# Conditioning vector's silu row built on the TensorE instead of loaded, one VectorE path for all first modulation columns, and a reordered opening schedule with retuned pacing

A Trainium2 kernel in Tile, reviewed for correctness before it was run.

## The reference

~~~python
import math
import jax, jax.numpy as jnp
from jax import lax
import numpy as np
D_MODEL = 1024
BATCH = 1
SEQ = 512
DEPTH = 1
CHUNK = 64
D_MIX = D_MODEL
D_A = D_MIX // 2
D_B = D_MIX - D_A
H_A = 8
DH_A = D_A // H_A
H_B = 8
DH_B = D_B // H_B
SGU_BLOCK = 128
Q_BLOCK = 128
D_FF = 2816
N_SUB = 3
OFF_Z_A = 0
OFF_Q = 2 * D_A
OFF_K = OFF_Q + D_B
OFF_V = OFF_K + D_B
OFF_F = OFF_V + D_B
N_IN = OFF_F + H_B
EPS = 1e-6
NEG_INF = -1e30
kernel_name = 'hybrid_sgu_fox_macaron_block'
def rms_norm(x, g):
    xf = x.astype(jnp.float32)
    y = xf * lax.rsqrt(jnp.mean(xf * xf, axis=-1, keepdims=True) + EPS)
    return (y * g.astype(jnp.float32)).astype(x.dtype)
def layer_norm(x, g, b):
    xf = x.astype(jnp.float32)
    mu = jnp.mean(xf, axis=-1, keepdims=True)
    xc = xf - mu
    y = xc * lax.rsqrt(jnp.mean(xc * xc, axis=-1, keepdims=True) + EPS)
    return (y * g.astype(jnp.float32) + b.astype(jnp.float32)).astype(x.dtype)
def modulate(x, g_pre, shift, scale):
    return rms_norm(x, g_pre) * (1 + scale[:, None, :]) + shift[:, None, :]
def swiglu(h, w_gate, w_up, w_down):
    return (jax.nn.silu(h @ w_gate) * (h @ w_up)) @ w_down
def spatial_gating(z, ln_g, ln_b, w_s, b_s):
    b_, s_, _ = z.shape
    z = jax.nn.gelu(z)
    u, v = z[..., :D_A], z[..., D_A:]
    v = layer_norm(v, ln_g, ln_b)
    v = v.reshape(b_, s_ // SGU_BLOCK, SGU_BLOCK, H_A, DH_A)
    pos = jnp.arange(SGU_BLOCK)
    mask = (pos[None, :] // CHUNK) <= (pos[:, None] // CHUNK)
    w = jnp.where(mask[None], w_s, jnp.zeros((), w_s.dtype))
    gate = jnp.einsum('hij,bnjhc->bnihc', w, v) + b_s.T[None, None, :, :, None]
    return u * gate.reshape(b_, s_, D_A)
def forgetting_attention(q, k, v, log_f):
    s_ = q.shape[2]
    cum = jnp.cumsum(log_f, axis=-1)
    scale = DH_B ** -0.5
    outs = []
    for blk in range(s_ // Q_BLOCK):
        q0 = blk * Q_BLOCK
        q1 = q0 + Q_BLOCK
        logits = jnp.einsum('bhqd,bhkd->bhqk', q[:, :, q0:q1], k[:, :, :q1]).astype(jnp.float32) * scale
        logits = logits + cum[:, :, q0:q1, None] - cum[:, :, None, :q1]
        qpos = q0 + jnp.arange(Q_BLOCK)
        kpos = jnp.arange(q1)
        logits = jnp.where(kpos[None, :] <= qpos[:, None], logits, NEG_INF)
        p = jax.nn.softmax(logits, axis=-1).astype(v.dtype)
        outs.append(jnp.einsum('bhqk,bhkd->bhqd', p, v[:, :, :q1]))
    return jnp.concatenate(outs, axis=2)
def hybrid_mixer(h, w_in, sgu_ln_g, sgu_ln_b, sgu_w, sgu_b, fox_b_f, gnorm_a_g, gnorm_b_g, w_out):
    b_, s_, _ = h.shape
    proj = h @ w_in
    y_a = spatial_gating(proj[..., OFF_Z_A:OFF_Q], sgu_ln_g, sgu_ln_b, sgu_w, sgu_b)
    def heads(t):
        return t.reshape(b_, s_, H_B, DH_B).transpose(0, 2, 1, 3)
    q = heads(proj[..., OFF_Q:OFF_K])
    k = heads(proj[..., OFF_K:OFF_V])
    v = heads(proj[..., OFF_V:OFF_F])
    log_f = jax.nn.log_sigmoid(proj[..., OFF_F:N_IN].astype(jnp.float32)
                               + fox_b_f.astype(jnp.float32)).transpose(0, 2, 1)
    y_b = forgetting_attention(q, k, v, log_f).transpose(0, 2, 1, 3).reshape(b_, s_, D_B)
    y = jnp.concatenate([rms_norm(y_a, gnorm_a_g), rms_norm(y_b, gnorm_b_g)], axis=-1)
    return y @ w_out
def setup_inputs(seed: int = 0) -> dict:
    key = jax.random.key(seed)
    ks = jax.random.split(key, 20)
    f32 = jnp.float32
    n = lambda k, shape, s: jax.random.normal(k, shape, f32) * s
    return {
        'x': n(ks[0], (BATCH, SEQ, D_MODEL), 1.0),
        'c': n(ks[1], (BATCH, D_MODEL), 1.0),
        'w_ada': n(ks[2], (DEPTH, D_MODEL, N_SUB * 3 * D_MODEL), 0.1 * D_MODEL ** -0.5),
        'b_ada': n(ks[3], (DEPTH, N_SUB * 3 * D_MODEL), 0.01),
        'norm_pre_g': 1.0 + n(ks[4], (DEPTH, N_SUB, D_MODEL), 0.02),
        'norm_post_g': 1.0 + n(ks[5], (DEPTH, N_SUB, D_MODEL), 0.02),
        'ffn_w_gate': n(ks[6], (DEPTH, 2, D_MODEL, D_FF), D_MODEL ** -0.5),
        'ffn_w_up': n(ks[7], (DEPTH, 2, D_MODEL, D_FF), D_MODEL ** -0.5),
        'ffn_w_down': n(ks[8], (DEPTH, 2, D_FF, D_MODEL), D_FF ** -0.5),
        'w_in': n(ks[9], (DEPTH, D_MODEL, N_IN), D_MODEL ** -0.5),
        'sgu_ln_g': 1.0 + n(ks[10], (DEPTH, D_A), 0.02),
        'sgu_ln_b': n(ks[11], (DEPTH, D_A), 0.02),
        'sgu_w': n(ks[12], (DEPTH, H_A, SGU_BLOCK, SGU_BLOCK), SGU_BLOCK ** -0.5),
        'sgu_b': 1.0 + n(ks[13], (DEPTH, H_A, SGU_BLOCK), 0.02),
        'fox_b_f': 2.0 + n(ks[14], (DEPTH, H_B), 0.5),
        'gnorm_a_g': 1.0 + n(ks[15], (DEPTH, D_A), 0.02),
        'gnorm_b_g': 1.0 + n(ks[16], (DEPTH, D_B), 0.02),
        'w_out': n(ks[17], (DEPTH, D_MIX, D_MODEL), D_MIX ** -0.5),
    }
def reference(x, c, w_ada, b_ada, norm_pre_g, norm_post_g, ffn_w_gate, ffn_w_up, ffn_w_down,
              w_in, sgu_ln_g, sgu_ln_b, sgu_w, sgu_b, fox_b_f, gnorm_a_g, gnorm_b_g, w_out):
    b_ = x.shape[0]
    for l in range(DEPTH):
        mod = (jax.nn.silu(c) @ w_ada[l] + b_ada[l]).reshape(b_, N_SUB, 3, D_MODEL)
        shift, scale, gate = mod[:, :, 0], mod[:, :, 1], mod[:, :, 2]
        h = modulate(x, norm_pre_g[l, 0], shift[:, 0], scale[:, 0])
        h = swiglu(h, ffn_w_gate[l, 0], ffn_w_up[l, 0], ffn_w_down[l, 0])
        x = x + 0.5 * (1 + gate[:, 0, None, :]) * rms_norm(h, norm_post_g[l, 0])
        h = modulate(x, norm_pre_g[l, 1], shift[:, 1], scale[:, 1])
        h = hybrid_mixer(h, w_in[l], sgu_ln_g[l], sgu_ln_b[l], sgu_w[l], sgu_b[l], fox_b_f[l],
                         gnorm_a_g[l], gnorm_b_g[l], w_out[l])
        x = x + (1 + gate[:, 1, None, :]) * rms_norm(h, norm_post_g[l, 1])
        h = modulate(x, norm_pre_g[l, 2], shift[:, 2], scale[:, 2])
        h = swiglu(h, ffn_w_gate[l, 1], ffn_w_up[l, 1], ffn_w_down[l, 1])
        x = x + 0.5 * (1 + gate[:, 2, None, :]) * rms_norm(h, norm_post_g[l, 2])
    return x
_first_inputs = setup_inputs
def setup_inputs(seed=0):
    import zlib
    import numpy as np
    out = dict(_first_inputs(seed))
    spreads = {}
    factors = {'norm_post_g': 2.973,
     'sgu_ln_g': 8.0,
     'sgu_ln_b': 8.0,
     'sgu_b': 7.465,
     'gnorm_a_g': 5.815,
     'gnorm_b_g': 5.674}
    for name, (base, spread) in spreads.items():
        noise = np.random.default_rng([zlib.crc32(name.encode()), seed]).standard_normal(out[name].shape)
        drawn = base * np.exp(spread * noise) if base else spread * noise
        out[name] = __import__('jax').numpy.asarray(drawn.astype(out[name].dtype))
    for name, factor in factors.items():
        out[name] = (out[name] * factor).astype(out[name].dtype)
    return out
_narrow_inputs = setup_inputs
def setup_inputs(seed=0):
    out = dict(_narrow_inputs(seed))
    wider = {'sgu_ln_g': 6.95, 'sgu_ln_b': 6.8, 'sgu_b': 6.5, 'gnorm_a_g': 4.9, 'gnorm_b_g': 4.91}
    for name, times in wider.items():
        mean = out[name].mean()
        out[name] = (mean + times * (out[name] - mean)).astype(out[name].dtype)
    return out
_drawn_inputs = setup_inputs
def setup_inputs(seed=0):
    import zlib
    import numpy as np
    out = dict(_drawn_inputs(seed))
    spreads = {}
    factors = {}
    for name, (base, spread) in spreads.items():
        noise = np.random.default_rng([zlib.crc32(name.encode()), seed]).standard_normal(out[name].shape)
        drawn = base * np.exp(spread * noise) if base else spread * noise
        out[name] = __import__('jax').numpy.asarray(drawn.astype(out[name].dtype))
    for name, factor in factors.items():
        out[name] = (out[name] * factor).astype(out[name].dtype)
    return out
~~~

## The kernel before

This version passed the check below.

Parts that the change does not touch are left out, as marked.

~~~python
from contextlib import ExitStack
import numpy as np
import concourse.bass as bass
import concourse.tile as tile
from concourse import mybir
from concourse._compat import with_exitstack
F32 = mybir.dt.float32
F32R = mybir.dt.float32r
BF16 = mybir.dt.bfloat16
I32 = mybir.dt.int32
AF = mybir.ActivationFunctionType
ALU = mybir.AluOpType
AX = mybir.AxisListType
P = 128
D = 1024
KT = D // P
T = 512
TT = T // P
HT = T // 2
FF = 2816
NF = FF // P
GROUPS = (range(0, 7), range(7, 14), range(14, 22))
NH = 8
DH = 64
NVF = NH * (DH + 1)
EPS = 1e-6
AHEAD = 2
MM = 1 / 2400
FILL_SCORES = (
    1.3, 0, 0.9, 0.9, 0.7, 0.9, 0.8, 0, 0, 1.7, 1.9, 0, 0, 0.7, 1.4, 0.2, 1.9, 0.3, 0.5, 0.2, 0.6,
    0.7, 0, 1.1, 0.4, 0.4, 0, 0, 0.4, 1.6, 0.7, 0.7, 0.4, 1, 0.7,
)
FILL_TURNS = (
    1.3, 0.3, 0.9, 1.4, 2.1, 2.5, 1, 1.6, 1.5, 0.4, 0.8, 0.6, 0.9, 1.1, 0.5, 1.5, 0.4, 1.2, 0.2,
    1.2, 1.4, 1.7, 1.4, 0.4, 9, 0.4, 0.4, 0, 0.7, 1.3, 0.7, 0.5, 0.7, 0.7, 0.7,
)
PACE = {
    "col00": True, "column_rstd0": 0.05, "column_rstd1": 0.75, "column_rstd2": 0.9, "do_vf0": 2.9, "finish001": 1.41,
    "finish011": 3.14, "finish100": 3.9, "finish110": 2.5, "finish111": 0.05, "finish200": 3.0, "finish210": 0.05,
    "finish211": 0.45, "modulate010": 0.3, "modulate020": 0.2, "modulate021": 2.1, "mw12": 0.05, "mw3": 2.0,
    "mw4": 1.2, "mwe0": "gpsimd", "mwe1": "vector", "mwe3": "vector", "mwe5": "gpsimd", "mwe6": "transfer",
    "norm_b00": 1.0, "norm_b01": 1.0, "norm_b11": 2.35, "norm_b20": 2.1, "norm_b21": 2.1, "nwe20": "gpsimd",
    "nwh00": 1.6, "nwh10": 2.0, "nwh11": 2.0, "nwh20": 0.05, "nwh21": 0.35, "nwh30": 0.62, "nwh31": 2.3, "nwl00": 0.8,
    "nwl01": 1.3, "nwl11": 1.0, "nwl20": 3.2, "nwl30": 4.7, "pf0": 1.2, "qke21": "vector", "sbe21": False,
    "sbe30": False, "second_weights0": 4.7, "spatial_norm0": 1.3, "spatial_norm2": 0.05, "ssd007": False,
    "ssd013": False, "ssd016": False, "sse103": False, "sse105": False, "sse113": True, "sso5": False, "sso7": False,
    "ssp4": False, "ssp5": False, "ssp7": False, "values00": 0.25, "values10": 0.05, "values20": 0.5, "wait00": 1.0,
    "wait10": 2.0, "wait11": 4.4, "wbe01": "gpsimd", "wo_weights0": 5.95, "wo_weights1": 4.1, "woe1": "gpsimd",
    "woe3": "gpsimd", "woe5": "gpsimd", "woe7": "gpsimd", "z00": 0.8, "z11": 0.8,
}
def pace(name, usual):
    return PACE.get(name, usual)
BY_PE = (0, 1)
START = """
    q0 m0 W0 q1 q2 m1 C q3 W1 m2 r +0 k12 h0.0 t0 v0.0 x0 h0.1 y0 v0.1 c +1 k12 G0.0 U0.0 t1 x1 h1.0 v1.0 y1 g0.0 u0.0
    h1.1 v1.1 W2 m3 G0.1 U0.1 g0.1 u0.1 G1.0 g1.0 G1.1 g1.1 +2 t2 x2 y2 U1.0 u1.0 U1.1 u1.1 m4 h2.0 h2.1 +3 t3 x3 v2.0 y3
    G0.2 g0.2 U0.2 u0.2 G1.2 g1.2 U1.2 u1.2 m5 v2.1 G0.3 g0.3 U0.3 u0.3 +4 t4 x4 y4 G1.3 g1.3 U1.3 u1.3
    G2.0 g2.0 G2.1 g2.1 G2.2 g2.2 G2.3 g2.3 m6 U2.0 u2.0 U2.1 u2.1 U2.2 u2.2 U2.3 u2.3 +5 t5 x5 y5
    G0.4 g0.4 U0.4 u0.4 G1.4 g1.4 U1.4 u1.4 G2.4 g2.4 U2.4 u2.4 m7 +6 t6 x6 y6
    G0.5 g0.5 U0.5 u0.5 G1.5 g1.5 U1.5 u1.5 G2.5 g2.5 U2.5 u2.5 +7 t7 x7 y7 W3
    G0.6 g0.6 U0.6 u0.6 G1.6 g1.6 U1.6 u1.6 G2.6 g2.6 U2.6 u2.6
    G0.7 g0.7 U0.7 u0.7 G1.7 g1.7 U1.7 u1.7 G2.7 g2.7 U2.7 u2.7 W4
"""
WSLOT = 1040
GSLOT = 1024
HALVES = (slice(0, HT), slice(HT, T))
ALL = slice(0, T)
C_GPRE, C_GPOST, C_BADA, C_C, C_GA, C_GB, C_BS = 0, 24, 48, 120, 128, 132, 136
NCOL = 144
@with_exitstack
def kernel_body(ctx: ExitStack, tc: tile.TileContext, a: dict, out: bass.AP):
    nc = tc.nc
    PSUM = bass.MemoryType.PSUM
    cst = ctx.enter_context(tc.tile_pool(name="cst", bufs=1))
    xp = ctx.enter_context(tc.tile_pool(name="xp", bufs=4))
    hp_ = ctx.enter_context(tc.tile_pool(name="hp", bufs=8))
    yp_ = ctx.enter_context(tc.tile_pool(name="yp", bufs=4))
    wp = ctx.enter_context(tc.tile_pool(name="wp", bufs=8))
    rp = ctx.enter_context(tc.tile_pool(name="rp", bufs=2))
    t2p = ctx.enter_context(tc.tile_pool(name="t2p", bufs=4))
    c1p = ctx.enter_context(tc.tile_pool(name="c1p", bufs=1))
    smp = ctx.enter_context(tc.tile_pool(name="smp", bufs=2))
    ps_mm = ctx.enter_context(tc.tile_pool(name="ps_mm", bufs=6, space=PSUM))
    ps_ax = ctx.enter_context(tc.tile_pool(name="ps_ax", bufs=2, space=PSUM))
    def xtile(shape, dt, name):
        return xp.tile(shape, dt, tag="x", name=name)
    def htile(shape, dt, name):
        return hp_.tile(shape, dt, tag="h", name=name)
    def ytl(shape, dt, name):
        return yp_.tile(shape, dt, tag="y", name=name)
    def wtile(shape, dt, name):
        return wp.tile(shape, dt, tag="w", name=name)
    def t2(name, dt=F32):
        return t2p.tile([P, T], dt, tag="t2", name=name)
    def c1(name, dt=F32):
        return c1p.tile([P, HT], dt, tag="c1", name=name, bufs=5)
    def psmm(name):
        return ps_mm.tile([P, T], F32, tag="mm", name=name)
    def psax(name):
        return ps_ax.tile([P, T], F32, tag="ax", name=name)
    cols = cst.tile([P, NCOL], F32, name="cols")
    nc.sync.dma_start(cols, a["cols"])
    k128 = cst.tile([P, 2 * P], F32, name="k128")
    nc.sync.dma_start(k128, a["k128"])
    ident, ones_d = (k128[:, i * P : (i + 1) * P] for i in range(2))
    eps_col = cst.tile([P, 1], F32, name="eps_col")
    nc.vector.memset(eps_col, EPS)
    x = []
    for k in range(KT):
        xk = cst.tile([P, T], F32, name=f"x{k}", tag=f"x{k}")
        nc.sync.dma_start(xk, a["xT"][:, k, :])
        x.append(xk)
    one_col = cst.tile([P, 1], F32, name="one_col")
# ... lines 114 to 119 left out
    def tick(us):
        for th in list(side):
            th[1] += us
            while th[1] > 0:
# ... lines 124 to 133 left out
    loads = []
    def expect(src, width):
        loads.append((src, width))
    arrived = []
    def load_next(parts=1):
        if loads:
            src, width = loads.pop(0)
            raw = rp.tile([P, 2 * WSLOT], F32, tag="raw", name="raw")
            for i in range(parts):
                c = slice(i * width // parts, (i + 1) * width // parts)
                nc.sync.dma_start(raw[:, c], src[:, c])
            arrived.append(raw)
    class Pair:
        def __init__(self, n):
            self.n, self.raw, self.u, self.done = n, arrived.pop(0), [None, None], 0
        def hi(self, j, alloc=None):
            w = [P, 2, WSLOT] if alloc is None else [P, 2, D]
            self.u[j] = (alloc or wtile)(w, F32R, "wu")
            nc.scalar.copy(self.u[j][:, 0, : self.n], self.raw[:, j * self.n : (j + 1) * self.n])
        def lo(self, j, how="vector"):
            u, n = self.u[j], self.n
            raw, hi = self.raw[:, j * n : (j + 1) * n], u[:, 0, :n].bitcast(F32)
            if how == "transfer":
                nc.scalar.activation(u[:, 1, :n], hi, AF.Copy, scale=-1.0)
                nc.gpsimd.dma_start(u[:, 1, :n], raw, accum_op=ALU.add)
            else:
                (nc.vector if how == "vector" else nc.gpsimd).tensor_sub(u[:, 1, :n], raw, hi)
            self.done += 1
            if self.done == 2:
# ... lines 163 to 169 left out
    def mm3(ps, lh, ll, rh, rl, start, stop):
        nc.tensor.matmul(ps, lhsT=lh, rhs=rh, start=start, stop=False)
        nc.tensor.matmul(ps, lhsT=lh, rhs=rl, start=False, stop=False)
        nc.tensor.matmul(ps, lhsT=ll, rhs=rh, start=False, stop=stop)
        return 3 * ps.shape[-1] * MM
    def rsqrt_col(dst, ms, shape, tag, scale=1.0):
        m, w, q, r = (smp.tile(shape, F32, tag=f"{tag}{i}", name=f"rs{i}") for i in range(4))
# ... lines 177 to 186 left out
    def rsqrt_row(ms, scale=1.0, load=0.0):
        r = c1p.tile([P, HT], F32, tag="rstd", name="rstd", bufs=2)
# ... lines 189 to 195 left out
    class SumSq:
        def __init__(self):
            self.sum = c1p.tile([P, HT], F32, tag="ssum", name="ssum", bufs=2)
            self.first, self.kept = True, None
        def flush(self):
            if self.kept is not None:
                nc.vector.tensor_add(self.sum, self.sum, self.kept)
                self.kept = None
        def add(self, src, name):
            if self.first:
                nc.scalar.activation(self.sum, src, AF.Square)
                self.first = False
                return
            sq = c1("sq")
            nc.scalar.activation(sq, src, AF.Square)
            self.flush()
            if pace(name, True):
                self.kept = sq
            else:
                nc.gpsimd.tensor_add(self.sum, self.sum, sq)
        @property
        def acc(self):
            self.flush()
            return self.sum
    sc = cst.tile([P, KT], F32, name="sc")
    nc.scalar.activation(sc, cols[:, C_C : C_C + KT], AF.Silu)
    mod = cst.tile([P, 9 * KT], F32, name="mod")
    G1 = [cst.tile([P, KT], F32, name=f"G1_{i}") for i in range(3)]
    G2 = [cst.tile([P, KT], F32, name=f"G2_{i}") for i in range(3)]
    crow = cst.tile([P, D], F32, name="crow")
    msum = cst.tile([P, 9 * KT], F32, name="msum")
    def mod_load(kt):
        raws = []
        for j in range(2):
            if kt in BY_PE:
                raw, src = htile([P, KT, P], F32, "mraw0"), a["w_ada_k"][j, BY_PE.index(kt)].rearrange("p (k n) -> p k n", n=P)
            else:
                raw, src = htile([P, D], F32, "mraw0"), a["w_ada"][j, kt]
            nc.sync.dma_start(raw, src)
            raws.append(raw)
        return raws
    def mod_column(j, kt, raw):
        nc.vector.scalar_tensor_tensor(raw, raw, 1.0, crow, op0=ALU.mult, op1=ALU.mult,
                                       accum_out=msum[:, j * KT + kt : j * KT + kt + 1])
    def mod_first(kt, raws):
        both = lambda c: c[:, : 2 * KT].rearrange("p (j k) -> p j k", j=2)[:, :, kt]
        if kt in BY_PE:
            ps = psax("ps_mod")
            for j in range(2):
                for k in range(KT):
                    nc.tensor.matmul(ps[:, j : j + 1], lhsT=raws[j][:, k], rhs=sc[:, k : k + 1], start=j + k == 0, stop=j == 1 and k == KT - 1)
            src = ps[:, :2]
        else:
            for j in range(2):
                mod_column(j, kt, raws[j])
            src = both(msum)
        nc.vector.tensor_add(both(mod), src, both(cols[:, C_BADA : C_BADA + 9 * KT]))
        mod_scale(0, slice(kt, kt + 1))
    def mod_load_late(j, kt, spare):
        raw = htile([P, D], F32, "mrawh") if spare else rp.tile([P, D], F32, tag="mraw", name="mraw", bufs=1)
        nc.sync.dma_start(raw, a["w_ada"][j, kt])
        return j, kt, raw
    def mod_finish(j):
        js = slice(j * KT, (j + 1) * KT)
        nc.vector.tensor_add(mod[:, js], msum[:, js], cols[:, C_BADA + js.start : C_BADA + js.stop])
        if j % 3 == 2:
            mod_gate(j // 3)
        elif j % 3 == 1:
            mod_scale(j // 3, slice(0, KT))
    def mod_scale(i, ks):
        j = (3 * i + 1) * KT
        nc.vector.scalar_tensor_tensor(
            G1[i][:, ks], mod[:, j + ks.start : j + ks.stop], 1.0, cols[:, C_GPRE + i * KT + ks.start : C_GPRE + i * KT + ks.stop],
            op0=ALU.add, op1=ALU.mult)
    def mod_gate(i):
        j = (3 * i + 2) * KT
        nc.vector.scalar_tensor_tensor(
            G2[i], mod[:, j : j + KT], 1.0, cols[:, C_GPOST + i * KT : C_GPOST + (i + 1) * KT], op0=ALU.add, op1=ALU.mult)
        if i != 1:
            nc.vector.tensor_scalar(G2[i], G2[i], 0.5, None, op0=ALU.mult)
    def warm(func):
        nc.scalar.activation(smp.tile([P, 1], F32, tag="warm", name="warm"), eps_col, func)
    xm = [None] * KT
    def shift(i, k):
        return mod[:, 3 * i * KT + k : 3 * i * KT + k + 1]
    def row_rstd(ssum, scale=1.0, load=0.0):
        ps = psax("ps_stat")
        nc.tensor.matmul(ps[:, :HT], lhsT=ones_d, rhs=ssum, start=True, stop=True)
        yield pace("row_rstd0", 0.5)
        return (yield from rsqrt_row(ps[:, :HT], scale, load))
    def column_rstd(ssum, scale=1.0, copy=False):
        ps = psax("ps_stat")
        ms, pr = ps[:, HT : HT + 2], ps[:, :HT]
        for j in range(2):
            nc.tensor.matmul(ms[:, j : j + 1], lhsT=ssum[:, j * P : (j + 1) * P], rhs=one_col, start=j == 0, stop=j == 1)
        yield pace("column_rstd0", 0.5)
        r = smp.tile([P, 2], F32, tag="cr", name="cr")
        rsqrt_col(r, ms, [P, 2], "crs", scale / D)
        yield pace("column_rstd1", 2.0)
        for j in range(2):
            nc.tensor.matmul(pr[:, j * P : (j + 1) * P], lhsT=r[:, j : j + 1].broadcast_to([P, P]), rhs=ident, start=j == 0, stop=j == 1)
        yield pace("column_rstd2", 0.3)
        if copy:
            rs = c1p.tile([P, HT], F32, tag="rstd", name="rstd", bufs=2)
            nc.scalar.copy(rs, pr)
            return rs
        return pr
    def finish(i, cs, ysl, ss):
# ... lines 304 to 308 left out
        for k in range(KT + 1):
            if k < KT:
                z[k] = c1("z")
                nc.vector.scalar_tensor_tensor(z[k], ysl(k, cs), G2[i][:, k : k + 1], r, op0=ALU.mult, op1=ALU.mult)
            if k:
                xs = x[k - 1][:, cs]
# ... lines 315 to 318 left out
        if pace(f"col{i}{cs.start // HT}", i == 1):
            r = yield from column_rstd(ss2.acc, copy=pace(f"colc{i}{cs.start // HT}", False))
        else:
            r = yield from row_rstd(ss2.acc)
# ... lines 323 to 328 left out
    def modulate(i, cs, rstd):
        t = [None] * KT
        for k in range(KT + 2):
            if k < KT:
                if cs.start == 0 and k % 2 == 0:
                    xmt = xtile([P, 2, 2, T], F32R, f"xm{k}")
                    xm[k], xm[k + 1] = xmt[:, 0], xmt[:, 1]
                t[k] = c1("xt")
                nc.vector.scalar_tensor_tensor(t[k], x[k][:, cs], G1[i][:, k : k + 1], rstd, op0=ALU.mult, op1=ALU.mult)
                nc.scalar.activation(xm[k][:, 0, cs], t[k], AF.Identity, bias=shift(i, k))
            if k >= 2:
# ... lines 340 to 343 left out
    def finish_last(cs, ysl, ypair, ss):
# ... lines 345 to 347 left out
        for k in (0, 4, 2, 6):
            eng = nc.gpsimd if k == 2 else nc.vector
            ks = (k, k + 1)
            for e in ks:
                eng.tensor_mul(ysl(e, cs), ysl(e, cs), r)
            for e in ks:
                eng.tensor_add(ysl(e, cs), ysl(e, cs), x[e][:, cs])
                if k == KT - 2:
                    nc.sync.dma_start(out[:, e, cs], ysl(e, cs))
            if k < KT - 2:
                nc.sync.dma_start(out[:, k : k + 2, cs], ypair(k, cs))
            yield pace("finish_last2", 1.6)
    def ffn(s, i, nskew, begun, units, behind, hook, half_done):
# ... lines 361 to 366 left out
        def gate_up(fs, cs, th=None):
            n = cs.stop - cs.start
            if i:
                hook(fs)
            ps = {f: (psmm("pg"), psmm("pu")) for f in fs}
            runs = [(f, e) for f in fs for e in range(2)]
            for ks in [(k,) for k in range(KT)] if th else [range(KT)]:
# ... lines 374 to 382 left out
                if th:
                    tick(len(runs) * w)
            return ps
        def activate(f, ps, cs, mods=None):
            pg, pu = ps
            n = cs.stop - cs.start
            if h[f] is None:
                h[f] = htile([P, 2, T], F32R, f"h{f}")
            sg = t2("sg")[:, :n]
            nc.scalar.activation(sg, pg[:, :n], AF.Silu)
            nc.vector.tensor_mul(sg, sg, pu[:, :n])
            nc.scalar.copy(h[f][:, 0, cs], sg)
            if mods:
                mods()
# ... lines 397 to 402 left out
        if begun:
            ahead()
            between(0, True)
        for g, fs in enumerate(GROUPS):
            fs = list(fs)
            sk = fs[:nskew] if g == 0 else []
            for c, cs in enumerate(HALVES if sk else ()):
                waiting = []
                for j, f in enumerate(sk):
                    if j % 2 == 0 and j == 0:
                        ps = gate_up([f, f + 1], cs, behind[c])
                        finish_side(behind[c])
                    elif j > 1:
                        ps = gate_up([f], cs)
                    else:
                        continue
                    ready, waiting = waiting, list(ps.items())
                    for e, pp in ready if not c else ready + waiting:
                        activate(e, pp, cs)
# ... lines 422 to 426 left out
                for e, pp in waiting:
                    activate(e, pp, cs)
            for f in fs[len(sk):]:
                more = lambda: between(2 if g < 2 else 1, g < 2)
                if f in begun:
# ... lines 432 to 436 left out
                if f == fs[-1]:
                    more()
            if g == len(GROUPS) - 1:
                warm(AF.Abs_reciprocal_sqrt)
            nk = len(fs)
            final = g == len(GROUPS) - 1
            for cs in HALVES if final else (ALL,):
                n = cs.stop - cs.start
                ss = SumSq() if final else None
                for m in range(KT):
                    u = units[g, m // 2 * 2][m % 2]
                    ps = psmm("pd")
                    for kk, f in enumerate(fs):
                        c = slice(kk * P, (kk + 1) * P)
                        w = mm3(ps[:, :n], u[:, 0, c], u[:, 1, c], h[f][:, 0, cs], h[f][:, 1, cs], kk == 0, kk == nk - 1)
                        if kk % 4 == 3 and not (final and m == KT - 1 and kk == nk - 1):
                            tick(4 * w)
                    if g == 0:
                        if m % 2 == 0:
                            ytile[m // 2] = ytl([P, 2, T], F32, f"y{m // 2}")
                        nc.scalar.copy(ysl(m, cs), ps)
                    else:
                        nc.vector.tensor_add(ysl(m, cs), ysl(m, cs), ps[:, :n])
                    if final:
                        ss.add(ysl(m, cs), f"ssd{i}{cs.start // HT}{m}")
                        if i == 2:
                            nc.scalar.activation(ysl(m, cs), ysl(m, cs), AF.Copy, scale=G2[2][:, m : m + 1])
                        if m == KT - 1:
                            tick(nk % 4 * w or 4 * w)
                        if i == 0 and cs.start:
                            hook(m)
                        elif i == 0 and m % 2 == 1:
                            between(1)
                    else:
# ... lines 471 to 475 left out
    def ffn_order():
        for g, fs in enumerate(GROUPS):
            for f in fs:
                yield f, D
            for m in range(0, KT, 2):
                yield (g, m), len(fs) * P
    def expect_ffn(s):
        for key, n in ffn_order():
            expect(a["wgu"][s, key] if isinstance(key, int) else a[f"wd{key[0]}"][s, key[1] // 2], 2 * n)
    expect_ffn(0)
    for i in range(2):
        expect(a["wvf"][i], 4 * NVF)
    for j in range(2):
        for i in range(2):
            expect(a["wz"][j, i], 4 * T)
    expect(a["wqk"][0], 2 * D)
    expect(a["wsT"], NH * P)
    expect(a["trisel"], T + NH)
    for hp in range(1, NH // 2):
        expect(a["wqk"][hp], 2 * D)
    for j in range(2):
        for i in range(2):
            expect(a["wo"][j, i], 4 * T)
    expect_ffn(1)
    ctx.enter_context(tc.manual_schedule())
    warm(AF.Abs_reciprocal_sqrt)
    raw0, first, split, pend, t0, r0, rows_c = {}, {}, {}, {}, {}, [], a["c_row"]
    ps0, keep = psax("ps_stat"), psmm("keep")
    def begin_stat(i):
        for k in (2 * i, 2 * i + 1):
            sq = t2("sq0")
            nc.scalar.activation(sq, x[k], AF.Square)
            if k % 2 == 0:
                before = sq
            else:
                nc.vector.tensor_add(sq, sq, before)
                nc.tensor.matmul(ps0, lhsT=ones_d, rhs=sq, start=k == 1, stop=k == KT - 1)
    def begin_rstd():
        rw = wtile([P, 3, T], F32, "r0")
        r, w, q = (rw[:, i] for i in range(3))
        nc.scalar.activation(w, ps0, AF.Abs_reciprocal_sqrt, bias=eps_col)
        nc.vector.scalar_tensor_tensor(q, w, -0.5, w, op0=ALU.mult, op1=ALU.mult)
        nc.vector.scalar_tensor_tensor(q, ps0, EPS, q, op0=ALU.add, op1=ALU.mult)
        nc.vector.scalar_tensor_tensor(r, q, 1.5, w, op0=ALU.add, op1=ALU.mult)
        r0.append(r)
    def begin(step):
        op, f, k = step[0], int(step[1:].split(".")[0] or 0), int(step[-1]) if "." in step else 0
        if op == "m":
            raw0[f] = mod_load(f)
        elif op == "W":
            load_next(2 if f == 0 else 1)
        elif op == "k":
            for _ in range(f):
                nc.tensor.matmul(keep[:, :P], lhsT=ident, rhs=ident, start=True, stop=True)
        elif op == "q":
            begin_stat(f)
        elif op == "r":
            begin_rstd()
        elif op == "h":
            if f not in split:
                split[f] = Pair(D)
                first[f] = split[f].u
            split[f].hi(k)
        elif op in "vp":
            p = split[f]
            eng = nc.vector if op == "v" else nc.gpsimd
            eng.tensor_sub(p.u[k][:, 1, :D], p.raw[:, k * D : (k + 1) * D], p.u[k][:, 0, :D].bitcast(F32))
        elif op == "C":
            nc.sync.dma_start(crow, rows_c.partition_broadcast(P))
        elif op == "c":
            nc.scalar.activation(crow, crow, AF.Silu)
        elif op == "+":
            mod_first(f, raw0[f])
            if f % 2 == 0:
                xmt = xtile([P, 2, 2, T], F32R, f"xm{f}")
                xm[f], xm[f + 1] = xmt[:, 0], xmt[:, 1]
        elif op == "t":
            t0[f] = t2("xt0")
            nc.vector.scalar_tensor_tensor(t0[f], x[f], G1[0][:, f : f + 1], r0[0], op0=ALU.mult, op1=ALU.mult)
        elif op == "x":
            nc.scalar.activation(xm[f][:, 0, :], t0[f], AF.Identity, bias=shift(0, f))
        elif op == "y":
            nc.vector.scalar_tensor_tensor(xm[f][:, 1, :], t0[f], shift(0, f), xm[f][:, 0, :].bitcast(F32), op0=ALU.add, op1=ALU.subtract)
        elif op in "GUgu":
            if f not in pend:
                pend[f] = psmm("pg"), psmm("pu")
            j, part = "GU".index(op.upper()), op.islower()
            ps, w = pend[f][j], first[f][j][:, int(part), k * P : (k + 1) * P]
            started[f, j] = started.get((f, j), 0) + 1
            n = started[f, j]
            nc.tensor.matmul(ps, lhsT=w, rhs=xm[k][:, 0, :], start=n == 1, stop=n == 2 * KT and part)
            if not part:
                nc.tensor.matmul(ps, lhsT=w, rhs=xm[k][:, 1, :], start=False, stop=n == 2 * KT)
    started = {}
    for step in START.split():
        begin(step)
    late = [(j, kt) for j in (2, 4, 3, 5, 7, 6, 8) for kt in range(KT)]
    held = []
    def between(n, spare=False):
        if n and late and not held:
            held.append(mod_load_late(*late.pop(0), False))
        now, held[:n] = held[:n], []
        for j, kt, raw in now:
            mod_column(j, kt, raw)
            if kt == KT - 1:
                mod_finish(j)
        while late and len(held) < 1 + spare:
            held.append(mod_load_late(*late.pop(0), len(held) == 1))
    pv = [None] * 4
    spent, split_done = [0], [0]
    def first_hook(m):
        spent[0] = m + 1
    def mix_weights():
        yield pace("mw", 1.0)
        for n, step in enumerate("h0 h1 h2 h3 l0 l1 l2 l3 h4 h5 l4 l5 h6 h7 l6 l7".split()):
            j = int(step[1])
            if step[0] == "h":
# ... lines 593 to 606 left out
    def first_half_done(cs, ysl, ypair, ss):
        chain.append(beside(finish(0, cs, ysl, ss)))
        if cs.start == 0:
            thm.append(beside(mix_weights()))
    ffn(0, 0, 0, pend, {f: None for f in pend}, None, first_hook, first_half_done)
    kb16 = cst.tile([P, 2 * P], BF16, name="kb16")
    nc.sync.dma_start(kb16, a["kb16"])
    id16, msk16 = kb16[:, 0:P], kb16[:, P : 2 * P]
    fb = cst.tile([P, NH], F32, name="fb")
    nc.sync.dma_start(fb, a["rows"][0:1, 2 * T : 2 * T + NH].partition_broadcast(P))
    vaug = [None] * TT
    flog = cst.tile([P, TT, NH], F32, name="flog")
# ... lines 619 to 623 left out
    def do_vf(j):
        hw = NVF // 2
        runs = [(tt, hf) for tt in (2 * j, 2 * j + 1) for hf in range(2)]
        ps = {r: psmm("pvf") for r in runs}
        for k in range(KT):
            need(chain[j], 1, HALVES[j], k)
# ... lines 630 to 636 left out
        for tt in (2 * j, 2 * j + 1):
            vaug[tt] = htile([P, NH, 2 * DH], F32R, f"va{tt}")
        def evacuate():
            for tt, hf in runs:
                src = ps[tt, hf][:, :hw].rearrange("p (h e) -> p h e", e=DH + 1)
                nc.vector.tensor_add(flog[:, tt, 4 * hf : 4 * hf + 4], src[:, :, DH], fb[:, 4 * hf : 4 * hf + 4])
                los = []
                for par in range(2):
                    dst = vaug[tt][:, 4 * hf + par : 4 * hf + 4 : 2, :]
                    hi, lo = (dst[:, :, 0:DH], dst[:, :, DH:]) if par == 0 else (dst[:, :, DH:], dst[:, :, 0:DH])
                    nc.scalar.copy(hi, src[:, par::2, 0:DH])
                    los.append((lo, src[:, par::2, 0:DH], hi))
                for lo, sv, hi in los:
                    nc.vector.tensor_sub(lo, sv, hi.bitcast(F32))
                yield pace("do_vf0", 2.5)
        return beside(evacuate())
    def zmm(wz, tt):
        ps = psmm("pz")
        ts_ = slice(tt * P, (tt + 1) * P)
        for k in range(KT):
# ... lines 657 to 699 left out
    sel = cst.tile([P, NH], F32R, name="sel")
# ... lines 701 to 726 left out
    def norm_v(j):
# ... lines 728 to 730 left out
        r = smp.tile([P, 2], F32, tag="vr", name="vr")
# ... lines 732 to 746 left out
    for tt in range(TT):
        ps = zmm(wzv, tt)
        if tt % 2 == 0:
            vt[tt // 2] = htile([P, 2, T], F32, f"vt{tt // 2}")
            ag[tt // 2] = smp.tile([P, 2, 2], F32, tag="ag", name="ag")
        nc.scalar.activation(vsl(tt), ps, AF.Gelu_apprx_tanh)
        st = smp.tile([P, 6], F32, tag="bn", name="bn")
# ... lines 754 to 760 left out
    cum = rp.tile([P, T], F32R, tag="mraw", name="cum", bufs=1)
    nc.gpsimd.memset(cum.bitcast(F32), 0.0)
    def gates():
        fv = flog.rearrange("p t h -> p (t h)")
        fab = smp.tile([P, TT * NH], F32, tag="fab", name="fab", bufs=1)
# ... lines 766 to 770 left out
        lf = smp.tile([P, TT, 2, NH], F32R, tag="lf", name="lf", bufs=1)
# ... lines 772 to 810 left out
    def scores(h, qb):
# ... lines 812 to 820 left out
        nmx = smp.tile([P, 1], F32, tag="nmx", name="nmx", bufs=4)
        nc.vector.tensor_reduce(nmx, ps[:, :nk], axis=AX.X, op=ALU.max, negate=True)
        p = t2("p")
        den = smp.tile([P, 1], F32, tag="den", name="den", bufs=4)
# ... lines 825 to 831 left out
    COLS = [{}, {}]
# ... lines 833 to 865 left out
    def values(hp, c):
# ... lines 867 to 889 left out
        if hp == 0:
            ssb[c] = c1p.tile([P, HT], F32, tag="ssum", name="ssb", bufs=2)
# ... lines 892 to 901 left out
    ra = smp.tile([P, TT], F32, tag="ra", name="ra", bufs=1)
# ... lines 903 to 914 left out
    def spatial_norm():
        sa = smp.tile([P, TT], F32, tag="sa", name="sa", bufs=1)
# ... lines 917 to 949 left out
    def out_second(m):
        if m % 2 == 0:
            po.append(ps_mm.tile([P, 2, HT], F32, tag="mm", name="po"))
        return out_mm(po[m // 2][:, m % 2], m, 0, 1, m % 2 == 0, False)
    due = [1]
    def out_first(ss):
        for m in range(KT):
            if m % 2 == 0:
                ps = ps_mm.tile([P, 2, HT], F32, tag="mm", name="po")
# ... lines 959 to 1035 left out
    fill = chained(spatial(), project_qk(1), spatial_turn(), project_qk(2), project_qk(3), out_first(sso))
    for i in range(len(order) + AHEAD + 1):
        if i < len(order):
            h, qb = order[i]
            fresh_pair = i == 0
            while h // 2 not in projected:
                tick(next(fill))
                fresh_pair = True
            if fresh_pair:
                run_fill(pace(f"pf{h // 2}", 1.3))
# ... lines 1046 to 1056 left out
        now = []
        if AHEAD <= i < len(order) + AHEAD:
            h, qb, p = done.pop(i - AHEAD)
            transpose_p(h, qb, p)
            if h % 2 == 1 and qb % 2 == 1:
                now.append((h, qb))
        run_fill(FILL_TURNS[i])
# ... lines 1064 to 1068 left out
    def second_weights():
        yield pace("nw", 0.1)
        gate = iter((0, 0, 0, 0, 4, 6, 8, 8))
        for f in range(4):
            p = Pair(D)
            units2[f] = p.u
            for j in range(2):
                g = next(gate)
                while done_b[0] < g:
                    yield pace("second_weights0", 0.3)
                p.hi(j)
                yield pace(f"nwh{f}{j}", 1.0)
# ... lines 1081 to 1084 left out
    def second_ready(fs):
        while len(have2) <= fs[-1] and len(have2) < 4:
            next(thw[0])
    th = beside(finish(1, HALVES[0], ysl2, sso))
# ... lines 1089 to 1093 left out
    for m in range(KT):
        t = out_mm(po[m // 2][:, m % 2], m, 1, 1, False, m % 2 == 1)
        if m < KT - 1:
            tick(t)
        if m % 4 == 0:
            yt[1][m // 4] = ytl([P, 4, HT], F32, f"yb{m // 4}")
        if m % 2 == 1:
            nc.scalar.copy(yt[1][m // 4][:, m % 4 - 1 : m % 4 + 1, :], po[m // 2])
            for e in (m - 1, m):
                ss.add(ysl2(e, HALVES[1]), f"sso{e}")
# ... lines 1104 to 1109 left out
    def second_half_done(cs, ysl, ypair, ss):
        beside(finish_last(cs, ysl, ypair, ss))
        while cs.start and side:
            finish_side(side[0])
    ffn(1, 2, 4, {}, units2, (th, last), second_ready, second_half_done)
def _layout(inp):
    f = np.ascontiguousarray
    g = {k: np.asarray(v) for k, v in inp.items()}
    o = {}
    o["xT"] = f(g["x"][0].T.reshape(KT, P, T).transpose(1, 0, 2))
    col = np.empty((P, NCOL), np.float32)
    col[:, C_GPRE : C_GPRE + 24] = g["norm_pre_g"][0].reshape(24, P).T
    col[:, C_GPOST : C_GPOST + 24] = g["norm_post_g"][0].reshape(24, P).T
    col[:, C_BADA : C_BADA + 72] = g["b_ada"][0].reshape(72, P).T
    col[:, C_C : C_C + 8] = g["c"][0].reshape(8, P).T
    col[:, C_GA : C_GA + 4] = g["gnorm_a_g"][0].reshape(4, P).T
    col[:, C_GB : C_GB + 4] = g["gnorm_b_g"][0].reshape(4, P).T
    col[:, C_BS : C_BS + 8] = g["sgu_b"][0].T
    o["cols"] = col
    wa = g["w_ada"][0].reshape(KT, P, 9, KT, P)
    o["w_ada"] = f(wa.transpose(2, 3, 4, 0, 1).reshape(9, KT, P, D))
    o["w_ada_k"] = f(wa[:, :, :2, list(BY_PE)].transpose(2, 3, 1, 0, 4).reshape(2, len(BY_PE), P, D))
    o["c_row"] = f(g["c"][0])[None, :]
    wg = g["ffn_w_gate"][0].reshape(2, KT, P, NF, P).transpose(0, 3, 2, 1, 4).reshape(2, NF, P, D)
    wu = g["ffn_w_up"][0].reshape(2, KT, P, NF, P).transpose(0, 3, 2, 1, 4).reshape(2, NF, P, D)
    o["wgu"] = np.concatenate([wg, wu], axis=-1)
    wd = g["ffn_w_down"][0].reshape(2, NF, P, 4, 2, P)
    for i, fs in enumerate(GROUPS):
        o[f"wd{i}"] = f(wd[:, fs.start : fs.stop].transpose(0, 3, 2, 4, 1, 5).reshape(2, 4, P, 2 * len(fs) * P))
    w = g["w_in"][0]
    wz = w[:, :D].reshape(2, 4, P, 2, T)
    o["wz"] = f(wz.transpose(3, 0, 2, 1, 4).reshape(2, 2, P, 4 * T))
    wqk = w[:, D : 2 * D].reshape(KT, P, 2, 4, P)
    o["wqk"] = f(wqk.transpose(3, 1, 2, 0, 4).reshape(4, P, 2 * D))
    wv = w[:, 2 * D : 2 * D + 512].reshape(D, NH, DH)
    wf = w[:, 2 * D + 512 :].reshape(D, NH, 1)
    wvf = np.concatenate([wv, wf], axis=2).reshape(2, 4, P, NVF)
    o["wvf"] = f(wvf.transpose(0, 2, 1, 3).reshape(2, P, 4 * NVF))
    wo = g["w_out"][0].reshape(2, 4, P, 2, 4, P)
    o["wo"] = f(wo.transpose(0, 3, 2, 4, 1, 5).reshape(2, 2, P, 4 * T))
    o["wsT"] = f(g["sgu_w"][0].transpose(2, 0, 1).reshape(P, NH * P))
    o["rows"] = np.concatenate([g["sgu_ln_g"][0], g["sgu_ln_b"][0], g["fox_b_f"][0]])[None, :]
    return o
def _constants():
# ... lines 1154 to 1167 left out
def kernel(**inputs):
    import concourse.bacc as bacc
    from concourse.bass_utils import run_bass_kernel_spmd
    nc = bacc.Bacc("TRN2", target_bir_lowering=False, num_devices=1)
    arrays = {**_layout(inputs), **_constants()}
    aps = {
        n: nc.dram_tensor(n, v.shape, mybir.dt.from_np(v.dtype), kind="ExternalInput").ap() for n, v in arrays.items()
    }
    out = nc.dram_tensor("outT", (P, KT, T), F32, kind="ExternalOutput").ap()
# ... lines 1177 to 1179 left out
    o = r.results[0]["outT"]
    return np.ascontiguousarray(o.transpose(1, 0, 2).reshape(D, T).T)[None]
~~~

## The change

The change drops the second layout of `w_ada` and the DMA-broadcast `c_row`. `silu(c)` is already on chip as the columns of `sc`, so eight small matmuls against the identity spread it over all partitions, and two ScalarE copies put it into `crow`. Every shift and scale column of the first sub-layer then goes through `mod_column`, so the TensorE no longer multiplies `w_ada` blocks at the start. The opening list `START` and some pacing values are retuned to the shorter critical path.

~~~diff
--- before.py
+++ after.py
@@ -27,40 +27,39 @@
 AHEAD = 2
 MM = 1 / 2400
 FILL_SCORES = (
     1.3, 0, 0.9, 0.9, 0.7, 0.9, 0.8, 0, 0, 1.7, 1.9, 0, 0, 0.7, 1.4, 0.2, 1.9, 0.3, 0.5, 0.2, 0.6,
-    0.7, 0, 1.1, 0.4, 0.4, 0, 0, 0.4, 1.6, 0.7, 0.7, 0.4, 1, 0.7,
+    0.7, 0, 1.1, 0.7, 0.4, 0, 0, 0.4, 1.6, 0.1, 0.7, 0.4, 1, 0.7,
 )
 FILL_TURNS = (
     1.3, 0.3, 0.9, 1.4, 2.1, 2.5, 1, 1.6, 1.5, 0.4, 0.8, 0.6, 0.9, 1.1, 0.5, 1.5, 0.4, 1.2, 0.2,
     1.2, 1.4, 1.7, 1.4, 0.4, 9, 0.4, 0.4, 0, 0.7, 1.3, 0.7, 0.5, 0.7, 0.7, 0.7,
 )
 PACE = {
-    "col00": True, "column_rstd0": 0.05, "column_rstd1": 0.75, "column_rstd2": 0.9, "do_vf0": 2.9, "finish001": 1.41,
+    "col00": True, "column_rstd0": 0.05, "column_rstd1": 0.75, "column_rstd2": 0.9, "do_vf0": 2.04, "finish001": 1.41,
     "finish011": 3.14, "finish100": 3.9, "finish110": 2.5, "finish111": 0.05, "finish200": 3.0, "finish210": 0.05,
     "finish211": 0.45, "modulate010": 0.3, "modulate020": 0.2, "modulate021": 2.1, "mw12": 0.05, "mw3": 2.0,
     "mw4": 1.2, "mwe0": "gpsimd", "mwe1": "vector", "mwe3": "vector", "mwe5": "gpsimd", "mwe6": "transfer",
-    "norm_b00": 1.0, "norm_b01": 1.0, "norm_b11": 2.35, "norm_b20": 2.1, "norm_b21": 2.1, "nwe20": "gpsimd",
-    "nwh00": 1.6, "nwh10": 2.0, "nwh11": 2.0, "nwh20": 0.05, "nwh21": 0.35, "nwh30": 0.62, "nwh31": 2.3, "nwl00": 0.8,
-    "nwl01": 1.3, "nwl11": 1.0, "nwl20": 3.2, "nwl30": 4.7, "pf0": 1.2, "qke21": "vector", "sbe21": False,
-    "sbe30": False, "second_weights0": 4.7, "spatial_norm0": 1.3, "spatial_norm2": 0.05, "ssd007": False,
-    "ssd013": False, "ssd016": False, "sse103": False, "sse105": False, "sse113": True, "sso5": False, "sso7": False,
-    "ssp4": False, "ssp5": False, "ssp7": False, "values00": 0.25, "values10": 0.05, "values20": 0.5, "wait00": 1.0,
-    "wait10": 2.0, "wait11": 4.4, "wbe01": "gpsimd", "wo_weights0": 5.95, "wo_weights1": 4.1, "woe1": "gpsimd",
-    "woe3": "gpsimd", "woe5": "gpsimd", "woe7": "gpsimd", "z00": 0.8, "z11": 0.8,
+    "norm_b00": 1.0, "norm_b01": 1.0, "norm_b10": 0.74, "norm_b11": 2.35, "norm_b20": 2.1, "norm_b21": 2.1,
+    "nwe20": "gpsimd", "nwh00": 1.6, "nwh10": 2.0, "nwh11": 2.0, "nwh20": 0.05, "nwh21": 0.35, "nwh30": 0.62,
+    "nwh31": 2.3, "nwl00": 0.8, "nwl01": 1.3, "nwl10": 1.66, "nwl11": 1.0, "nwl20": 3.2, "nwl30": 4.7, "pf0": 1.2,
+    "qke21": "vector", "sbe21": False, "sbe30": False, "second_weights0": 4.7, "spatial_norm0": 1.3,
+    "spatial_norm2": 0.05, "ssd001": True, "ssd007": False, "ssd011": False, "ssd013": False, "ssd016": False,
+    "sse103": False, "sse105": False, "sse113": True, "sso3": False, "sso5": True, "sso7": False, "ssp1": False,
+    "ssp4": False, "ssp5": False, "ssp6": False, "ssp7": False, "values00": 0.25, "values10": 0.05, "values20": 0.5,
+    "wait00": 1.0, "wait10": 2.0, "wait11": 4.4, "wbe01": "gpsimd", "wo_weights0": 5.95, "wo_weights1": 4.1,
+    "woe1": "gpsimd", "woe3": "gpsimd", "woe5": "gpsimd", "woe7": "gpsimd", "z00": 0.8, "z11": 0.8,
 }
 def pace(name, usual):
     return PACE.get(name, usual)
-BY_PE = (0, 1)
 START = """
-    q0 m0 W0 q1 q2 m1 C q3 W1 m2 r +0 k12 h0.0 t0 v0.0 x0 h0.1 y0 v0.1 c +1 k12 G0.0 U0.0 t1 x1 h1.0 v1.0 y1 g0.0 u0.0
-    h1.1 v1.1 W2 m3 G0.1 U0.1 g0.1 u0.1 G1.0 g1.0 G1.1 g1.1 +2 t2 x2 y2 U1.0 u1.0 U1.1 u1.1 m4 h2.0 h2.1 +3 t3 x3 v2.0 y3
-    G0.2 g0.2 U0.2 u0.2 G1.2 g1.2 U1.2 u1.2 m5 v2.1 G0.3 g0.3 U0.3 u0.3 +4 t4 x4 y4 G1.3 g1.3 U1.3 u1.3
-    G2.0 g2.0 G2.1 g2.1 G2.2 g2.2 G2.3 g2.3 m6 U2.0 u2.0 U2.1 u2.1 U2.2 u2.2 U2.3 u2.3 +5 t5 x5 y5
-    G0.4 g0.4 U0.4 u0.4 G1.4 g1.4 U1.4 u1.4 G2.4 g2.4 U2.4 u2.4 m7 +6 t6 x6 y6
-    G0.5 g0.5 U0.5 u0.5 G1.5 g1.5 U1.5 u1.5 G2.5 g2.5 U2.5 u2.5 +7 t7 x7 y7 W3
-    G0.6 g0.6 U0.6 u0.6 G1.6 g1.6 U1.6 u1.6 G2.6 g2.6 U2.6 u2.6
-    G0.7 g0.7 U0.7 u0.7 G1.7 g1.7 U1.7 u1.7 G2.7 g2.7 U2.7 u2.7 W4
+    C q0 m0 W0 q1 q2 m1 q3 W1 m2 +0 r k12 h0.0 t0 v0.0 x0 h0.1 y0 v0.1 +1 G0.0 U0.0 t1 x1 h1.0 v1.0 y1 g0.0 u0.0
+    h1.1 v1.1 W2 g0.1 u0.1 G1.0 g1.0 k16 G1.1 m3 G0.1 U0.1 g1.1 +2 t2 x2 y2 U1.0 u1.0 U1.1 k10 u1.1 m4 h2.0 h2.1 +3
+    t3 x3 v2.0 y3 G0.2 U0.2 u0.2 G1.2 g1.2 U1.2 u1.2 m5 v2.1 g0.2 G0.3 g0.3 U0.3 u0.3 +4 t4 x4 y4 G1.3 g1.3 U1.3
+    u1.3 G2.0 g2.0 G2.1 g2.1 G2.2 g2.2 G2.3 g2.3 m6 U2.0 u2.0 U2.1 u2.1 U2.2 u2.2 U2.3 u2.3 +5 t5 x5 y5 G0.4 g0.4
+    U0.4 u0.4 G1.4 g1.4 U1.4 u1.4 G2.4 g2.4 U2.4 u2.4 G0.5 m7 +6 t6 x6 g1.5 U1.5 u1.5 y6 g0.5 U0.5 u0.5 G1.5 G2.5
+    g2.5 +7 t7 x7 U2.5 u2.5 y7 W3 G0.6 g0.6 U0.6 u0.6 G1.6 U1.6 g1.6 u1.6 G2.6 g2.6 U2.6 G0.7 g0.7 U0.7 u2.6 u0.7
+    G1.7 g1.7 U1.7 u1.7 G2.7 W4 g2.7 U2.7 u2.7
 """
 WSLOT = 1040
 GSLOT = 1024
 HALVES = (slice(0, HT), slice(HT, T))
@@ -226,31 +225,20 @@
     msum = cst.tile([P, 9 * KT], F32, name="msum")
     def mod_load(kt):
         raws = []
         for j in range(2):
-            if kt in BY_PE:
-                raw, src = htile([P, KT, P], F32, "mraw0"), a["w_ada_k"][j, BY_PE.index(kt)].rearrange("p (k n) -> p k n", n=P)
-            else:
-                raw, src = htile([P, D], F32, "mraw0"), a["w_ada"][j, kt]
-            nc.sync.dma_start(raw, src)
+            raw = htile([P, D], F32, "mraw0")
+            nc.sync.dma_start(raw, a["w_ada"][j, kt])
             raws.append(raw)
         return raws
     def mod_column(j, kt, raw):
         nc.vector.scalar_tensor_tensor(raw, raw, 1.0, crow, op0=ALU.mult, op1=ALU.mult,
                                        accum_out=msum[:, j * KT + kt : j * KT + kt + 1])
     def mod_first(kt, raws):
         both = lambda c: c[:, : 2 * KT].rearrange("p (j k) -> p j k", j=2)[:, :, kt]
-        if kt in BY_PE:
-            ps = psax("ps_mod")
-            for j in range(2):
-                for k in range(KT):
-                    nc.tensor.matmul(ps[:, j : j + 1], lhsT=raws[j][:, k], rhs=sc[:, k : k + 1], start=j + k == 0, stop=j == 1 and k == KT - 1)
-            src = ps[:, :2]
-        else:
-            for j in range(2):
-                mod_column(j, kt, raws[j])
-            src = both(msum)
-        nc.vector.tensor_add(both(mod), src, both(cols[:, C_BADA : C_BADA + 9 * KT]))
+        for j in range(2):
+            mod_column(j, kt, raws[j])
+        nc.vector.tensor_add(both(mod), both(msum), both(cols[:, C_BADA : C_BADA + 9 * KT]))
         mod_scale(0, slice(kt, kt + 1))
     def mod_load_late(j, kt, spare):
         raw = htile([P, D], F32, "mrawh") if spare else rp.tile([P, D], F32, tag="mraw", name="mraw", bufs=1)
         nc.sync.dma_start(raw, a["w_ada"][j, kt])
@@ -498,9 +486,9 @@
             expect(a["wo"][j, i], 4 * T)
     expect_ffn(1)
     ctx.enter_context(tc.manual_schedule())
     warm(AF.Abs_reciprocal_sqrt)
-    raw0, first, split, pend, t0, r0, rows_c = {}, {}, {}, {}, {}, [], a["c_row"]
+    raw0, first, split, pend, t0, r0 = {}, {}, {}, {}, {}, []
     ps0, keep = psax("ps_stat"), psmm("keep")
     def begin_stat(i):
         for k in (2 * i, 2 * i + 1):
             sq = t2("sq0")
@@ -540,11 +528,13 @@
             p = split[f]
             eng = nc.vector if op == "v" else nc.gpsimd
             eng.tensor_sub(p.u[k][:, 1, :D], p.raw[:, k * D : (k + 1) * D], p.u[k][:, 0, :D].bitcast(F32))
         elif op == "C":
-            nc.sync.dma_start(crow, rows_c.partition_broadcast(P))
-        elif op == "c":
-            nc.scalar.activation(crow, crow, AF.Silu)
+            for half, ps in enumerate((keep, psmm("ps_row"))):
+                for k in range(4):
+                    nc.tensor.matmul(ps[:, k * P : (k + 1) * P], lhsT=sc[:, 4 * half + k : 4 * half + k + 1].broadcast_to([P, P]), rhs=ident,
+                                     start=k == 0, stop=k == 3)
+                nc.scalar.copy(crow[:, half * T : (half + 1) * T], ps)
         elif op == "+":
             mod_first(f, raw0[f])
             if f % 2 == 0:
                 xmt = xtile([P, 2, 2, T], F32R, f"xm{f}")
@@ -1127,10 +1117,8 @@
     col[:, C_BS : C_BS + 8] = g["sgu_b"][0].T
     o["cols"] = col
     wa = g["w_ada"][0].reshape(KT, P, 9, KT, P)
     o["w_ada"] = f(wa.transpose(2, 3, 4, 0, 1).reshape(9, KT, P, D))
-    o["w_ada_k"] = f(wa[:, :, :2, list(BY_PE)].transpose(2, 3, 1, 0, 4).reshape(2, len(BY_PE), P, D))
-    o["c_row"] = f(g["c"][0])[None, :]
     wg = g["ffn_w_gate"][0].reshape(2, KT, P, NF, P).transpose(0, 3, 2, 1, 4).reshape(2, NF, P, D)
     wu = g["ffn_w_up"][0].reshape(2, KT, P, NF, P).transpose(0, 3, 2, 1, 4).reshape(2, NF, P, D)
     o["wgu"] = np.concatenate([wg, wu], axis=-1)
     wd = g["ffn_w_down"][0].reshape(2, NF, P, 4, 2, P)
~~~

## The check

The check is the build for the chip, then a run in the instruction-level simulator with its race detector on. The run must end, and the outputs must be finite and agree with the reference within bounds. The ways it can end:

A. it passes
B. a data race: two accesses to the same memory (SBUF, PSUM or DRAM) that nothing orders, a PSUM bank conflict among them
C. a semaphore race: a wait that different increments can meet, or an increment or clear that is not ordered with a wait and can change what the wait sees
D. deadlock or hang: instructions wait on each other for ever, whether the build finds the cycle, the simulator stops, or the run times out
E. NaN or inf turns up in an output or on the way
F. wrong values: finite, but they differ from the reference by more than the check allows
G. a read of memory that was never written or still holds another tile's data, or an access out of bounds
H. the build refuses the kernel: no space, an operand or instruction that the hardware rules do not allow, or a check of the builder such as low-precision accumulation
I. the chip stops the program with an error

## The review, before the run

**Value of `crow`.** The new step multiplies `lhsT=sc[:, k:k+1].broadcast_to([P, P])` by `rhs=ident`. Output [m, n] is the sum over p of sc[p, k]·ident[p, n], which is sc[n, k] on every row. `_layout` puts c[k·128+p] at column `C_C + k`, so `crow[:, k*P + n]` is silu(c)[k·128+n]. That is the order of `w_ada`'s last axis, (k, p) after `transpose(2, 3, 4, 0, 1)`. The two halves cover k = 0..3 and 4..7, or 512 columns each. Safe.

**PSUM bits.** Each half fills one bank with four groups of 128 columns, `start=k == 0`. As the Trainium skill's "PSUM — Partial Sum Buffer" page explains, the first matmul clears the bank's bits, so the other three overwrite their own columns. All 512 columns are written before `nc.scalar.copy` reads them. `column_rstd` already uses this idiom and the same fp32 broadcast operand.

**`ps_mm` slots (6).** `keep`, `ps_row`, pg0, pu0, pg1 and pu1 make exactly six. The late `k16` and `k10` still write `keep` after `G1.0` has taken slots five and six. The seventh and eighth tiles come at `G2.0`, after `k10` and after the copy out of `ps_row`. No tile waits on a later instruction. The keep-warm matmuls overwrite `keep` only after the traced copy, and Tile orders that pair.

**`START` coverage.** Each of G, g, U, u appears once for f = 0..2 and k = 0..7, 96 steps. `started` therefore reaches 16 per bank, with `start` at the first step and `stop` at the last. The last steps are u0.7 and g0.7, u1.7 and g1.7, u2.7 and g2.7. The moved steps keep their needs:
- `r` comes before `t0`.
- `g0.1 u0.1` need `x1` but not `y1`; `G0.1 U0.1 G1.1` come after `y1`.
- `g1.5` before `G1.5` needs `x5` and `v1.0`.
- `G0.6` follows `y6`, and `G0.7` follows `y7`.
- `u2.0` follows `v2.1`.

**SBUF slots.**
- `raw` (2): `W2` follows `v0.0 v0.1`, `W3` follows `v1.1`, and `W4` follows `v2.1`.
- `h` (8): `m0` to `m2` hold six; `m3` comes after `+1`, and later loads reuse released tiles. `mraw0` stays 4 KiB per partition.
- `w` (8): six weight tiles plus `r0`.
- `t2` (4): at most two live.
- `x` (4): four `xm` tiles.

**DMA queue.** `+0` now needs `crow`, which depends only on `cols`, `k128`, PE and ACT. `cols` and `k128` are the first loads, so no sync-queue wait closes a cycle. The shown code has no remaining use of `c_row`, `w_ada_k`, `BY_PE` or step `c`.

**Modulation columns.** For kt 0 and 1, both `msum` columns are written by `accum_out` before `both(msum)` is read. The sum stays fp32, as it already was for kt ≥ 2. `raw` is scratch afterwards.

**Sums of squares.** A `False` entry flushes `kept` and then adds on GpSimd in SBUF, so the sum is unchanged. `"ssd001": True` equals the default. `sso5` now keeps one `c1` tile across the tick at m = 6, where `finish` may hold two more z/sq tiles plus its own kept one. That makes about four of five. `sso3` no longer keeps one across two ticks.

**Least trust.** The retuned `FILL_SCORES[24]`, `FILL_SCORES[30]`, `do_vf0`, `norm_b10` and `nwl10` move side work whose bodies are only partly shown. A shift there could leave a slot waiting on later work, or trace a read before its write. `do_vf0` falling from 2.9 to 2.04 evacuates PSUM sooner, which is the safe direction. `second_weights` waits on `done_b`, and scores wait on `projected`. The fill changes are 0.3 and 0.6 µs, and the first sits beside the 9 in `FILL_TURNS[24]`.

Chances: A 0.89, B 0.01, C 0.01, D 0.04, E 0.01, F 0.01, G 0.01, H 0.02, I 0.00.

Forecast: A

## The result

The version passed the check. It also gave the right result on a Trainium2 chip.

## Which parts matter

Each of these was run through the same check:

- the change without its part at lines 38 to 49 (from `"col00": True, "column_rstd0": 0.05, "column_rstd1": 0.75, "column_rst`) of the kernel before: passed the check

## Why

Four of the places where the new code could have gone wrong can be read from the printed code. Each is held by a line or a count that can be checked.

**Values in `crow`.** `lhsT=sc[:, 4 * half + k : 4 * half + k + 1].broadcast_to([P, P])` with `rhs=ident` puts sc[n, 4·half + k] in column n of its 128-column block on every partition. `_layout` stores c[k·128 + n] at column `C_C + k`, so the two halves give silu(c) in order over 1024 columns. That matches the last axis of `w_ada` after `transpose(2, 3, 4, 0, 1)`. With the operands swapped, each partition would hold its own value across each 128-column block, and the result would be finite and wrong (not run).

**The shared `keep` bank.** Step `C` writes 512 columns of `keep` and copies them out. The `k12`, `k16` and `k10` steps then overwrite `keep[:, :P]`. The copy is traced before those steps, so Tile makes the PE write wait for the ScalarE read. Within each bank, `start=k == 0` clears the bits once and the four matmuls write disjoint columns. A `k` step placed between the matmuls and the copy would have left the identity in the first 128 columns of `crow` (not run).

**PSUM slots.** `ps_mm` has six. `keep` and `ps_row` take theirs in `C`, pg0 and pu0 at `G0.0` and `U0.0`, pg1 at `G1.0` and pu1 at `U1.0`. That makes six. `G2.0` and `U2.0` need a seventh and an eighth. In code order the last use of `ps_row` is the copy in `C` and the last use of `keep` is `k10`, and both stand before `G2.0`. If a `k` step stood after `U2.0`, then `U2.0` at the latest would wait on the PE for a slot held by a tile that a later PE instruction still has to write. That would be a deadlock (not run).

**Order inside `START`.** `C` is first, so `crow` is written before `+0` reads it in `mod_column`. `r` stands before `t0`, which indexes `r0[0]`. Each `g` or `u` step follows the `v` step that writes its low half, and each `G` or `U` step follows the `y` step of its `xm`. Every pair (f, j) gets 16 steps, so `n == 1` and `n == 2 * KT` fall on the first and last. A dropped step would lose a product and leave `stop` unset (not run).

The modulation columns of kt = 0 and 1 now take the `mod_column` route that kt = 2 to 7 already took in the version before. Both `msum` entries are written through `accum_out` before `both(msum)` is read.

**The run with a part left out.** With the old `PACE` table in place, the rest of the change also passed. The new `crow`, the new `START` and the changed `FILL_SCORES` therefore do not depend on the new table. The retuned `PACE` table is not what makes the version pass, and the run with it shows no fault in it.

**Not settled.** No run isolates `FILL_SCORES`, or the new table on the old opening. The bodies behind several pacing names are left out, so their safety rests on the pass and not on a line that can be read. Nothing shown says whether the change is faster.

## On a chip

The version also gave the right result on a Trainium2 chip, so little is open for that one run. A simulator pass by itself does not fix what PSUM's written-bits hold when the kernel starts: the Trainium skill's "PSUM — Partial Sum Buffer" page says they persist from whatever ran before on that core. Here the code answers it, because the new groups open with `start=k == 0`.

## The review in hindsight

The forecast was right. The deciding steps were the derivation of `crow` against the `w_ada` layout and the count of PSUM tiles against six slots, with the last uses of `keep` and `ps_row` placed before `G2.0`. Both can be redone from the printed code.

There is a small error: "still write `keep` after `G1.0` has taken slots five and six". A tile takes its slot at its first write, and pu1 is first written at `U1.0`, which comes after `k16`. At most five slots are held at `k16`. The conclusion stands, since six are enough either way.

The review placed least trust in the retuned pacing. The run without the new `PACE` table passed as well, so that table carried no cure, and no fault that the check finds. The two `FILL_SCORES` values were in both runs and were not tested apart. The estimate of "about four of five" `c1` tiles leans on lines left out above and is not confirmed in itself.

## What to carry to other kernels

When a loaded row is replaced by one computed through the PE, write out one output element and compare its index order with the layout of the array that it multiplies. When a scratch PSUM tile gets a second use, list its last use in code order and count live tiles at the next first write, because a slot is taken at the first write and not at allocation. When a hand-ordered step list is permuted, check each step against its producers and recount the steps behind every `start` and `stop`.
